# A change to a kernel

A Trainium2 kernel in raw Bass. Each change is traced through the code before it is run; then its result is given, and at the end why.

## The inputs

From the reference program:

~~~python
D_MODEL = 1024
BATCH = 1
SEQ = 256
DEPTH = 2
GRID_W = 64
CTX_LEN = 256
D_FF = 2816
MIX_W = D_MODEL
A_W = MIX_W // 2
B_W = MIX_W - A_W
GMLP_GROUPS = 4
GMLP_CH = A_W // GMLP_GROUPS
GMLP_CHUNK = 128
HGRN_HEADS = 4
HGRN_K = B_W // HGRN_HEADS
HGRN_V = B_W // HGRN_HEADS
HGRN_CHUNK = 64
IN_W = 2 * A_W + 5 * B_W
N_MOD = 9
EPS = 1e-6
POS_THETA = 10000.0
_first_inputs = first_inputs
_narrow_inputs = first_inputs
HEAD_DIM = 128
BLOCK = 128
NEG_INF = -1e30
RET_HEADS = D_MODEL // 256
RET_DK = 128
RET_DV = 256
RET_CHUNK = 128
RET_THETA = 10000.0
SWA_HEADS = D_MODEL // HEAD_DIM
SWA_KV_HEADS = 2
WINDOW = 128
T5_BUCKETS = 32
T5_MAX_DIST = 128
AX_HEADS = D_MODEL // HEAD_DIM
AX_KV_HEADS = 2
AX_THETA = 10000.0
D_FF_2 = 4 * D_MODEL
N_EVEN = (DEPTH + 1) // 2
N_ODD = DEPTH // 2
RET_Q = RET_HEADS * RET_DK
RET_V = RET_HEADS * RET_DV
SWA_Q = SWA_HEADS * HEAD_DIM
SWA_KV = SWA_KV_HEADS * HEAD_DIM
EVEN_IN = 2 * RET_Q + 2 * RET_V + SWA_Q + 2 * SWA_KV
def setup_inputs(seed=0):
    out = dict(first_inputs(seed))
    for name, value in second_inputs(seed + 1).items():
        if name != "x":
            out[name + "_2"] = value
    return out
def setup_inputs(seed=0):
    import zlib
    import numpy as np
    out = dict(_drawn_inputs(seed))
    spreads = {}
    factors = {'norm_mix_2': 3.181,
     'ret_norm_2': 8.0,
     'swa_q_norm_2': 8.0,
     'swa_k_norm_2': 8.0,
     'swa_sink_2': 8.0,
     't5_table_2': 4.087,
     'ax_q_norm_2': 8.0,
     'ax_k_norm_2': 8.0,
     'norm_mlp_2': 3.478}
    for name, (base, spread) in spreads.items():
        noise = np.random.default_rng([zlib.crc32(name.encode()), seed]).standard_normal(out[name].shape)
        drawn = base * np.exp(spread * noise) if base else spread * noise
        out[name] = __import__('jax').numpy.asarray(drawn.astype(out[name].dtype))
    for name, factor in factors.items():
        out[name] = (out[name] * factor).astype(out[name].dtype)
    return out
~~~

## The kernel

This version passes the check below. Parts that the changes do not touch are left out, as marked.

~~~python
from contextlib import ExitStack
import numpy as np
import concourse.bass as bass
from concourse import mybir
from concourse.alu_op_type import AluOpType as ALU
F32 = mybir.dt.float32
F32R = mybir.dt.float32r
U8 = mybir.dt.uint8
ACT = mybir.ActivationFunctionType
AXX = mybir.AxisListType.X
P = 128
D = 1024
KB = D // P
NL = 256
# ... lines 15 to 21 left out
LEVELS = 7
# ... lines 23 to 78 left out
    for this, after in zip(plan, plan[1:] + [dict(kind=None)]):
# ... lines 80 to 137 left out
class Tally:
    def __init__(self, eng):
        self.eng, self.n, self.squares = eng, {}, 0
    def at(self, sem):
        return self.n.get(id(sem), 0)
    def skip(self, sem, by=1):
        self.n[id(sem)] = self.at(sem) + by
    def take(self, sem, by=1):
        self.skip(sem, by)
        self.eng.wait_ge(sem, self.at(sem))
def build(nc, T):
    ctx = ExitStack()
    with ctx:
        base = [nc.sbuf_base + (-nc.sbuf_base) % 64]
        def place(name, shape, dt=F32, at=None):
            size = int(np.prod(shape[1:])) * (1 if dt == U8 else 4)
            if at is None:
                at = base[0]
# ... lines 156 to 158 left out
        def room(nbytes):
            at = base[0]
# ... lines 161 to 163 left out
        def sem(name):
            return ctx.enter_context(nc.semaphore(name))
        X = place("X", [P, KB, 512])
        aH, aG, aZ, aT = room(32768), room(32768), room(57344), room(8192)
        HH = place("HH", [P, KB, 512], F32R, aH)
        HL = place("HL", [P, KB, 512], F32R, aH + 16384)
# ... lines 170 to 172 left out
        WH = place("WH", [P, 2, KB, 256], F32R)
        WL = place("WL", [P, 2, KB, 256], F32R)
# ... lines 175 to 180 left out
        MC = place("MC", [P, 2, 8, P], F32R, aM)
        MEND = place("MEND", [P, 2, P], F32R, aM + 8192)
        MASK = place("MASK", [P, 8, P], U8)
        SMALL = place("SMALL", [P, 4, P])
        ident, ones, rot_ret, rot_ax = (SMALL[:, i, :] for i in range(4))
        PR = place("PR", [P, PRM_N])
        SC = place("SC", [P, KB, 2])
        MODS = place("MODS", [P, 9, KB, 2])
        MT = place("MT", [P, KB, 2])
        WS = place("WS", [P, 4, P])
# ... lines 191 to 205 left out
        V, I = Ztm[:, 0], Ztm[:, 3]
        KK = Ztm[:, 1:3]
        U, Q, OG = Zfm[:, 0], Zfm[:, 1], Zfm[:, 2]
        LF = [place("LF0", [P, 4, 512], F32, aZ), place("LF1", [P, 4, 512], F32, aZ + 32768)]
        GHI = place("GHI", [P, 2, 4, 512], F32R, aH)
        GLO = place("GLO", [P, 2, 4, 512], F32R, aH + 16384)
        E = [place("E0", [P, 8, P], F32, aZ), place("E1", [P, 8, P], F32, aZ + 4096)]
        KF = place("KF", [P, 2, 4, P], F32, aZ + 32768)
        KS = place("KS", [P, 4, P], F32, aZ + 32768 + 4096)
        KE = [place("KE0", [P, 4, P], F32, aZ + 32768 + 4096), place("KE1", [P, 4, P], F32, aZ + 32768 + 6144)]
        RSH = place("RSH", [P, 4, 512], F32, aZ)
        T8 = place("T8", [P, 4, 512], F32, aT)
        PS = place("PS", [P, 4, P], F32, aZ + 32768 + 6144)
        LK = place("LK", [P, LEVELS, P], F32, aT)
        RQ = place("RQ", [P, LEVELS, P], F32, aT + 3584)
        QHAT = place("QHAT", [P, 2, 2, P])
        STATE = [place("ST0", [P, 4, 4, P], F32, aG + 8192), place("ST1", [P, 4, 4, P], F32, aG + 16384 + 8192)]
        LB = [place("LBA", [P, 2, 2, 512], F32, aG + 8192), place("LBB", [P, 2, 2, 512], F32, aG + 16384 + 8192)]
        Z2 = place("Z2", [P, 36, NL], F32, aZ)
        VA = Z2[:, 8:16, :].rearrange("p (b c) t -> p b (c t)", b=2)
# ... lines 226 to 239 left out
        MODP = PSA[:, 7, 0:2 * ADA_UNITS]
        def bank(i):
            return PSA[:, i, :]
        scratch = nc.dram_tensor("scratch_bias", (HEADS, P * 513), F32, kind="Internal")
        w_landed = [sem("w_landed0"), sem("w_landed1")]
        hi_ready, lo_ready = sem("hi_ready"), sem("lo_ready")
        mm_done = sem("mm_done")
        bank_read = [sem("bank_read0"), sem("bank_read1")]
        ada_landed = [sem("ada_landed0"), sem("ada_landed1")]
        zada_landed, ada_done = [sem(f"zada_landed{i}") for i in range(7)], sem("ada_done")
        par_landed, sums_landed, x_landed = sem("par_landed"), sem("sums_landed"), sem("x_landed")
        hot_landed = sem("hot_landed")
        cond_ready = sem("cond_ready")
        t5_ready, brel_mm, brel_ready = sem("t5_ready"), sem("brel_mm"), sem("brel_ready")
        bias_stored, bias_landed = sem("bias_stored"), sem("bias_landed")
        x_ready = sem("x_ready")
        sq_ready, sq_used = sem("sq_ready"), sem("sq_used")
        var_ready, std_ready = sem("var_ready"), sem("std_ready")
        t_ready, hh_ready, h_ready = sem("t_ready"), sem("hh_ready"), sem("h_ready")
        gh_ready, gl_ready = sem("gh_ready"), sem("gl_ready")
        dve_chain, act_chain = sem("dve_chain"), sem("act_chain")
        dve_to_act, act_to_dve = sem("dve_to_act"), sem("act_to_dve")
        dve_to_pe, act_to_pe = sem("dve_to_pe"), sem("act_to_pe")
# ... lines 263 to 269 stand in the diff
        ke_ready, u_ready, state_ready = sem("ke_ready"), sem("u_ready"), sem("state_ready")
        mods_read = sem("mods_read")
        gate_made, gate_read = sem("gate_made"), sem("gate_read")
        block = ctx.enter_context(nc.Block())
        LO_CREDIT, BANK_CREDIT, GL_CREDIT = 4, 2, 2
        def repeat(eng, n, body, loop=True, first=0):
            if loop and n > first + 1:
                with eng.Fori(first, n) as i:
                    body(i)
            else:
                for i in range(first, n):
                    body(i)
        def streams(tokens):
            return [(0, slice(0, NL))] + ([(1, slice(NL, 2 * NL))] if tokens == 512 else [])
        def bc(ap, n):
# ... lines 285 to 302 left out
        CHAIN = [(0, 2, 3, False), (1, 3, 2, False), (0, 3, 0, True), (1, 2, 1, True), (0, 0, 1, True), (1, 1, 0, True)]
        @block.sync
        def _(sp):
# ... lines 306 to 378 left out
        def _(pe):
# ... lines 380 to 387 left out
            def ada_unit(u, buf, src):
                for kb in range(KB):
                    mm = pe.matmul(MODP[:, bass.ds(u * 2, 2)], src[:, buf, kb, :], SC[:, kb, :],
                                   start=(kb == 0), stop=(kb == KB - 1))
                mm.then_inc(ada_done, 1)
# ... lines 393 to 397 left out
            def fm_slot(slot, par, j, N, src_hi, src_lo, nk=KB, start=True, stop=True, each=None):
                for kb in range(nk):
# ... lines 400 to 402 left out
                    for m in range(2):
                        w = slice(P * m, P * m + P)
                        mm = three(bank(2 * par + m)[:, 0:N], WH[:, j, kb, w], WL[:, j, kb, w], src_hi(kb), src_lo(kb),
                                   start and kb == 0, stop and kb == nk - 1)
                return mm
            def tm_slot(slot, par, j, blocks, each=None):
                per = blocks // 2
                for r in range(per):
                    for kb in range(KB):
# ... lines 412 to 415 left out
                        for m in range(2):
                            tb = per * m + r
                            t = slice(P * tb, P * tb + P)
                            mm = three(bank(2 * par + m)[:, 256 * r:256 * r + 256], HH[:, kb, t], HL[:, kb, t],
# ... lines 420 to 426 left out
            def norm(ph):
                N = ph["tokens"]
# ... lines 429 to 440 left out
            def weights_phase(ph, normed, before):
# ... lines 442 to 452 left out
                def body(it):
                    for j in range(2):
# ... lines 455 to 459 left out
                        if tm:
                            mm = tm_slot(slot, j, j, tm, each)
                        elif kind == "down":
                            g_hi, g_lo = (G2H, G2L) if ph["gate"] is None else (GH, GL)
                            mm = fm_slot(slot, j, j, N, lambda kb: g_hi[:, kb, 0:N], lambda kb: g_lo[:, kb, 0:N],
                                         nk=ph["kin"], each=g_block if j == 0 else None)
                        else:
                            mm = fm_slot(slot, j, j, N, lambda kb: HH[:, kb, 0:N], lambda kb: HL[:, kb, 0:N], each=each)
                        mm.then_inc(mm_done, 1)
# ... lines 469 to 473 left out
                def body_of_two_slot_units(it):
                    for v in range(2):
                        pe.wait_ge(bank_read[v], it * 2 + (ph["unit"] + BANK_CREDIT))
                        for j in range(2):
                            mm = fm_slot(it * 4 + (ph["slot"] + 2 * v + j), v, j, NL, lambda kb: G2H[:, 8 * j + kb, :],
                                         lambda kb: G2L[:, 8 * j + kb, :], start=(j == 0), stop=(j == 1),
                                         each=(lambda kb: g_block(8 * j + kb)) if v == 0 else None)
                            mm.then_inc(mm_done, 1)
# ... lines 482 to 494 left out
            def spatial_gate(ph, i):
# ... lines 496 to 500 left out
                for g in ((0, 1, 2) if i == 4 else (3,)):
                    if g == 3:
                        pe.wait_ge(gate_read, ph["layer"] + 1)
                    for tb in range(ph["tokens"] // P):
                        mm = pe.matmul(bank(4 + g % 3)[:, P * tb:P * tb + P], V[:, tb, P * g:P * g + P], WS[:, g, :],
                                       start=True, stop=True)
                    mm.then_inc(pe_to_dve, 1)
            def mixer(ph):
                l = ph["layer"]
                tbs, N = (4, 512) if l == 0 else (2, 256)
                read_out(ph)
                def chain_args(i):
                    d, tb, _, _ = CHAIN[i]
# ... lines 514 to 516 left out
                    if i >= 2:
                        n.take(exp_ready)
                    pe.matmul(bank(b), MEND[:, d, :], GHI[:, d, tb, :], start=True, stop=False)
                    pe.matmul(bank(b), MEND[:, d, :], GLO[:, d, tb, :], start=False, stop=True)
                    one = slice(126, 128) if d == 0 else slice(0, 2)
                    for h in range(4):
                        c = slice(P * h, P * h + P)
                        out = bank(b + 1)[:, 2 * h:2 * h + 2]
                        pe.matmul(out, GHI[:, d, tb, c], MC[:, d, 7, one], start=True, stop=False)
                        mm = pe.matmul(out, GLO[:, d, tb, c], MC[:, d, 7, one], start=False, stop=True)
                    mm.then_inc(arg_ready, 1)
                def chain_update(i):
                    d, tb, _, _ = CHAIN[i]
                    if i >= 2:
                        n.take(state_ready)
                    n.take(ke_ready)
                    for h in range(4):
                        c = slice(P * h, P * h + P)
                        mm = pe.matmul(bank(3 * (i % 2) + 2)[:, c], KE[i % 2][:, h, :], I[:, tb, c], start=True, stop=True)
                    mm.then_inc(u_ready, 1)
                for i in range(len(CHAIN) + 1):
                    if i < len(CHAIN):
                        chain_args(i)
                    if i >= 1:
# ... lines 541 to 595 stand in the diff
                    column_sums(bank(h)[:, 0:N], N=N)
                n.skip(gl_ready, 8)
            def rotate(mat, blocks):
                for i in range(blocks // 2):
                    mm = pe.matmul(bank(i), mat, Z2[:, 2 * i:2 * i + 2, :], start=True, stop=True)
                mm.then_inc(pe_to_dve, 1)
            def retention(ph):
                rotate(rot_ret, 8)
                n.take(dve_to_pe)
                for h in range(4):
                    for s in range(2):
                        mm = pe.matmul(bank(4 + h)[:, NL * s:NL * s + NL], Z2[:, 4 + h, P * s:P * s + P], Z2[:, h, :],
                                       start=True, stop=True)
                    mm.then_inc(pe_to_dve, 1)
                for h in range(4):
                    n.take(dve_to_pe)
                    for e in range(2):
                        for s in range(2):
                            mm = pe.matmul(bank(h)[:, NL * e:NL * e + NL], VA[:, s, NL * h + P * e:NL * h + P * e + P],
                                           RP[:, h, NL * s:NL * s + NL], start=(s == 0), stop=(s == 1))
                    mm.then_inc(pe_to_act, 1)
                for h in range(4):
                    n.take(sq_ready)
                    for e in range(2):
                        mm = pe.matmul(bank(4 + h // 2)[:, NL * (h % 2):NL * (h % 2) + NL], ones,
                                       S2[:, n.squares % 2, NL * e:NL * e + NL], start=(e == 0), stop=(e == 1))
                    mm.then_inc(sq_used, 1)
                    n.squares += 1
                n.skip(gl_ready, 4)
            def attention(ph):
# ... lines 626 to 635 left out
                for h in range(HEADS):
                    for b in range(2):
                        mm = pe.matmul(bank(h)[:, NL * b:NL * b + NL], Z2[:, q0 + h, P * b:P * b + P],
                                       Z2[:, k0 + h // 4, :], start=True, stop=True)
                    if h % 4 == 3:
                        mm.then_inc(pe_to_dve, 1)
                n.take(dve_to_pe)
                for h in range(HEADS):
                    if h >= 4:
                        n.take(kf_ready)
                    for jb in range(2):
                        for b in range(2):
                            mm = pe.transpose(bank(h % 4)[:, NL * jb + P * b:NL * jb + P * b + P],
                                              SB_[:, h, b, P * jb:P * jb + P], ident)
                    mm.then_inc(kt_ready, 1)
                n.take(kf_ready, 4)
                for h in range(HEADS):
                    for jb in range(2):
                        mm = pe.matmul(bank(4 + h // 2)[:, NL * (h % 2):NL * (h % 2) + NL],
                                       Z2[:, v0 + jb, P * (h // 4):P * (h // 4) + P], PT[:, h, NL * jb:NL * jb + NL],
                                       start=(jb == 0), stop=(jb == 1))
                    if h % 2:
                        mm.then_inc(o_ready, 1)
# ... lines 659 to 696 left out
        def _(act):
            n = Tally(act)
            def link(ins):
                ins.then_inc(act_chain, 1)
                n.take(act_chain)
# ... lines 702 to 720 left out
            def norm(ph):
                N = ph["tokens"]
# ... lines 723 to 745 left out
            def ffn_up(ph):
                N = ph["tokens"]
                u0 = ph["unit"] + BANK_CREDIT
                def body(it):
# ... lines 750 to 754 left out
                    for m in range(2):
                        act.wait_ge(bank_read[1], it * 2 + (u0 + m + 1))
                        act.activation(blk(GH, it * 2 + m, slice(0, N)), T2[:, m, 0:N], ACT.Copy).then_inc(gh_ready, 1)
# ... lines 758 to 788 left out
            def w_in(ph):
# ... lines 790 to 792 left out
                for i in range(14):
                    after_slot(ph, i // 2, i % 2, 2)
                    j, which = i % 2, i // 2
                    for m in range(2):
                        b = bank(2 * j + m)
                        if which in (0, 2, 3, 4):
                            per = token_major(ph, i) // 2
                            out = Ztm[:, {0: 0, 2: 1, 3: 2, 4: 3}[which], per * m:per * m + per, 256 * j:256 * j + 256]
                            ins = act.activation(out, b[:, 0:256 * per].rearrange("p (a f) -> p a f", a=per),
                                                 ACT.Copy if which else ACT.Gelu_apprx_tanh)
                        else:
                            dst, f = {1: (U, ACT.Gelu_apprx_tanh), 5: (Q, ACT.Silu), 6: (OG, ACT.Silu)}[which]
# ... lines 805 to 807 left out
            def in_proj(ph):
                for i in range(ph["slots"]):
                    after_slot(ph, i // 2, i % 2, 2)
                    j = i % 2
                    for m in range(2):
                        b = bank(2 * j + m)[:, 0:NL]
                        if ph["kind"] == "in_even" and 4 <= i < 8:
                            ins = act.activation(VA[:, m, 256 * (i - 4):256 * (i - 3)], b, ACT.Copy)
                        else:
                            silu = ph["kind"] == "in_even" and 8 <= i < 12
                            ins = act.activation(Z2[:, 2 * i + m, :], b, ACT.Silu if silu else ACT.Copy)
                        ins.then_inc(bank_read[j], 1)
            def prepare(ph, i):
                l, N = ph["layer"], ph["tokens"]
                if i == 2:
                    vs = VS[:, 0:4 * (N // P)]
                    n.take(dve_to_act)
                    act.activation(vs, vs, ACT.Sqrt).then_inc(act_to_dve, 1)
                if i in (5, 6):
                    for g in ((0, 1) if i == 5 else (2, 3)):
                        n.take(dve_to_act)
                        act.activation(GH[:, g, 0:N], T2[:, g % 2, 0:N], ACT.Copy).then_inc(gh_ready, 1)
                if i == 7 and l == 1:
                    n.take(dve_to_act)
                    act.activation(LB[0][:], LB[0][:], ACT.Exp).then_inc(act_to_dve, 1)
                    n.take(dve_to_act)
                    act.activation(LB[1][:, :, 0, :], LB[1][:, :, 0, :], ACT.Ln).then_inc(act_to_dve, 1)
                    n.take(dve_to_act)
                    act.activation(LB[0][:, :, 1, :], LB[0][:, :, 1, :], ACT.Ln).then_inc(act_to_dve, 1)
                if i in (8, 9):
# ... lines 838 to 840 left out
                    link(act.activation(LF[d][:], KK[:, d], ACT.Abs))
                    link(act.activation(LF[d][:], LF[d][:], ACT.Exp, scale=-1.0))
                    act.activation(LF[d][:], LF[d][:], ACT.Ln, bias=1.0).then_inc(act_to_dve, 1)
                if i == 10:
                    for d in range(2):
                        n.take(dve_to_act)
                        act.activation(KK[:, d], KK[:, d], ACT.Exp).then_inc(act_to_dve, 1)
                if i in (11, 12) and l == 1:
                    n.take(dve_to_act)
                    link(act.activation(T8[:], T8[:], ACT.Exp))
                    act.activation(T8[:], T8[:], ACT.Ln, bias=1.0).then_inc(act_to_dve, 1)
            def mixer(ph):
                l = ph["layer"]
                tbs, N = (4, 512) if l == 0 else (2, 256)
                read_out(ph)
                for d in range(2):
                    n.take(dve_to_act)
                    act.activation(GHI[:, d], LF[d][:], ACT.Copy).then_inc(act_to_dve, 1)
                for i, (d, tb, _, _) in enumerate(CHAIN):
                    b = 3 * (i % 2)
                    n.take(arg_ready)
                    if i == 0:
                        n.take(dve_to_act)
                    if i >= 2:
                        n.take(u_ready)
                    one = 1 if d == 0 else 0
# ... lines 867 to 891 stand in the diff
                for h in range(4):
                    n.take(var_ready)
                    act.activation(RSH[:, h, 0:N], RSH[:, h, 0:N], ACT.Sqrt).then_inc(std_ready, 1)
                for h in range(4):
                    n.take(dve_to_act)
                    act.activation(GH[:, 4 + h, 0:N], T2[:, h % 2, 0:N], ACT.Copy).then_inc(gh_ready, 1)
            def retention(ph):
                act.wait_ge(bc_landed, 32)
                link(act.activation(LG[:, 1, :], LG[:, 0, :], ACT.Abs))
                link(act.activation(LG[:, 1, :], LG[:, 1, :], ACT.Exp, scale=-1.0))
                act.activation(LG[:, 1, :], LG[:, 1, :], ACT.Ln, bias=1.0).then_inc(act_to_dve, 1)
                n.take(dve_to_act)
                act.activation(DK[:], DK[:], ACT.Exp).then_inc(act_to_dve, 1)
                for h in range(4):
                    n.take(pe_to_act)
                    act.activation(RY[:, 2 * h:2 * h + 2, :], bank(h).rearrange("p (e t) -> p e t", e=2), ACT.Copy)\
                        .then_inc(act_to_dve, 1)
                    square(512, bank(h))
                n.take(dve_to_act)
                act.activation(RRS[:], RRS[:], ACT.Sqrt).then_inc(act_to_dve, 1)
                for i in range(4):
                    n.take(dve_to_act)
                    act.activation(G2H[:, 2 * i:2 * i + 2, :], RY[:, 2 * i:2 * i + 2, :], ACT.Copy).then_inc(gh_ready, 1)
            def attention(ph):
# ... lines 916 to 920 left out
                act.activation(RS10[:], RS10[:], ACT.Sqrt).then_inc(act_to_dve, 1)
                n.take(dve_to_act)
                if even:
                    act.activation(SM[:, 2, :], SM[:, 2, :], ACT.Exp)
                for h in range(HEADS):
                    for b in range(2):
                        i = 2 * h + b
                        ins = act.activation(SB_[:, h, b, :], SB_[:, h, b, :], ACT.Exp, bias=SM[:, 1, i:i + 1],
                                             accum_out=SM[:, 3, i:i + 1])
                ins.then_inc(act_to_dve, 1)
                for h in range(HEADS):
                    n.take(kt_ready)
                    act.activation(PT[:, h, :], bank(h % 4), ACT.Copy).then_inc(kf_ready, 1)
                for i in range(4):
                    n.take(o_ready)
                    act.activation(G2H[:, g0 + 2 * i:g0 + 2 * i + 2, :], bank(4 + i).rearrange("p (a t) -> p a t", a=2),
                                   ACT.Copy).then_inc(gh_ready, 1)
            def setup(ph):
                act.wait_ge(sums_landed, 16)
                act.activation(MC[:], SUMS[:, 0:2048].rearrange("p (d v t) -> p d v t", d=2, v=8), ACT.Copy)
                act.activation(MEND[:], SUMS[:, 2048:2304].rearrange("p (d t) -> p d t", d=2), ACT.Copy)
# ... lines 942 to 958 left out
        def _(dve):
            n = Tally(dve)
            def link(ins):
                ins.then_inc(dve_chain, 1)
                n.take(dve_chain)
# ... lines 964 to 987 left out
            def inverse_rms(src, dst, width, signal, ready):
                dve.tensor_scalar(dst, src, 1.0 / width, EPS, ALU.mult, ALU.add).then_inc(signal, 1)
                n.take(ready)
                link(dve.reciprocal(dst, dst))
            def norm(ph):
# ... lines 993 to 1020 left out
                dve.wait_ge(gl_ready, n.at(gl_ready))
# ... lines 1022 to 1056 left out
            def ffn_up(ph):
                N = ph["tokens"]
# ... lines 1059 to 1075 left out
            def mlp_up(ph):
                u0, g0, l0 = ph["unit"] + BANK_CREDIT, n.at(gh_ready), n.at(gl_ready)
                def body(it):
                    for j in range(2):
                        after_slot(ph, it, j, 2)
                        c = slice(256 * j, 256 * j + 256)
                        for m in range(2):
                            dve.wait_ge(bank_read[j], it * 2 + (u0 + m + 1))
                            dve.wait_ge(gl_ready, it * 4 + (l0 + 2 * j + m - 3))
                            dve.tensor_tensor(T2[:, m, c], S2[:, m, c], S2[:, m, c], ALU.mult).then_inc(dve_to_act, 1)
                        for m in range(2):
                            b = it * 4 + (2 * j + m)
                            dve.wait_ge(gh_ready, it * 4 + (g0 + 2 * j + m + 1))
                            rest(blk(G2L, b, slice(0, NL)), T2[:, m, c], blk(G2H, b, slice(0, NL))).then_inc(gl_ready, 1)
# ... lines 1090 to 1118 left out
            def prepare(ph, i):
                l, N = ph["layer"], ph["tokens"]
                tbs = N // P
                if i == 2:
# ... lines 1123 to 1129 left out
                    dve.tensor_tensor(v3, v3, cols(vs, P), ALU.mult).then_inc(dve_to_pe, 1)
                if i in (5, 6):
# ... lines 1132 to 1134 left out
                    for g in ((0, 1) if i == 5 else (2, 3)):
# ... lines 1136 to 1143 left out
                        dve.tensor_tensor(t, t, U[:, g, 0:N], ALU.mult).then_inc(dve_to_act, 1)
# ... lines 1145 to 1151 left out
                if i in (8, 9):
# ... lines 1153 to 1155 left out
                    dve.tensor_tensor(KK[:, d], LF[d][:], KK[:, d], ALU.subtract).then_inc(dve_to_act, 1)
                if i == 10:
                    n.take(act_to_dve, 2)
                if i in (10, 11, 12) and l == 1:
# ... lines 1160 to 1163 left out
                    if i < 12:
# ... lines 1165 to 1170 left out
                        link(dve.tensor_tensor(KK[:, d], KK[:, d], bc(LB[0][:, d, 0, :], 4), ALU.mult))
            def lower_bounds():
# ... lines 1173 to 1177 left out
                n.take(act_to_dve)
# ... lines 1179 to 1181 left out
                dve.tensor_tensor(p0, p0, a, ALU.mult)
                link(dve.tensor_tensor(p1, p1, a, ALU.mult))
                link(dve.tensor_tensor(b, p0, p1, ALU.add))
                link(dve.tensor_tensor(b, b, p0, ALU.subtract))
                dve.tensor_scalar(p0, b, -1.0, 1.0, ALU.mult, ALU.add)
                dve.tensor_scalar(a, b, TINY, None, ALU.max).then_inc(dve_to_act, 1)
                n.take(act_to_dve)
                link(dve.tensor_scalar(p1, b, 0.0, NEG, ALU.is_le, ALU.mult))
                link(dve.tensor_tensor(a, a, p1, ALU.add))
                dve.tensor_scalar(p1, p0, TINY, None, ALU.max).then_inc(dve_to_act, 1)
                n.take(act_to_dve)
                link(dve.tensor_scalar(b, p0, 0.0, NEG, ALU.is_le, ALU.mult))
                link(dve.tensor_tensor(b, b, p1, ALU.add))
            def mixer(ph):
                l = ph["layer"]
                tbs, N = (4, 512) if l == 0 else (2, 256)
                read_out(ph)
                dve.engine_nop().then_inc(dve_to_act, 2)
                for d in range(2):
                    n.take(act_to_dve)
                    rest(GLO[:, d], LF[d][:], GHI[:, d]).then_inc(dve_to_pe, 1)
                dve.engine_nop().then_inc(dve_to_act, 1)
                def decayed(i):
                    d, tb, _, _ = CHAIN[i]
                    n.take(exp_ready)
                    ke = KE[i % 2][:].rearrange("p h f -> p (h f)")
                    dve.tensor_tensor(ke, ke, KK[:, d, tb, :], ALU.mult).then_inc(ke_ready, 1)
                def update(i):
                    d, tb, into, enters = CHAIN[i]
                    n.take(u_ready)
                    b = bank(3 * (i % 2) + 2)
                    for h in range(4):
                        c = b[:, P * h:P * h + P]
                        if enters:
                            ins = dve.scalar_tensor_tensor(STATE[d][:, into, h, :], STATE[d][:, tb, h, :],
                                                           DEC[:, d, tb, h:h + 1], c, ALU.mult, ALU.add)
                        else:
                            ins = dve.tensor_copy(STATE[d][:, into, h, :], c)
                    ins.then_inc(state_ready, 1)
                    n.take(state_ready)
                decayed(0)
                for i in range(len(CHAIN)):
                    if i + 1 < len(CHAIN):
                        decayed(i + 1)
                    update(i)
                def halves(x, v):
                    return x.rearrange("p (a two m) -> p a two m", two=2, m=1 << v)
# ... lines 1229 to 1242 stand in the diff
                            for v in range(4 * half, min(4 * half + 4, LEVELS)):
                                if half:
                                    next(picks, None)
                                e = halves(E[d][:, v, :], v)
                                dve.tensor_tensor(halves(LK[:, v, :], v)[:, :, k_half, :], e[:, :, k_half, :],
# ... lines 1248 to 1255 stand in the diff
                def pick(step):
                    h = step % 4
                    b = 2 if h % 2 else 4
                    for v in range(8):
                        if v:
                            n.take(dve_chain)
# ... lines 1262 to 1278 stand in the diff
                n.take(sq_used, 4)
                for h in range(4):
                    dve.tensor_scalar(RSH[:, h, 0:N], bank(h)[:, 0:N], 1.0 / P, EPS, ALU.mult, ALU.add).then_inc(var_ready, 1)
                def head(h):
                    n.take(std_ready)
                    link(dve.reciprocal(RSH[:, h, 0:N], RSH[:, h, 0:N]))
                    if h >= 2:
                        dve.wait_ge(gl_ready, n.at(gl_ready) - 1)
                    t = T2[:, h % 2, 0:N]
                    gg = PRM["g_hgrn"] + 4 * l + h
                    link(dve.scalar_tensor_tensor(t, Q[:, h, 0:N], PR[:, gg:gg + 1], RSH[:, h, 0:N], ALU.mult, ALU.mult))
                    dve.tensor_tensor(t, t, OG[:, h, 0:N], ALU.mult).then_inc(dve_to_act, 1)
                def lower(h):
                    n.take(gh_ready)
                    rest(GL[:, 4 + h, 0:N], T2[:, h % 2, 0:N], GH[:, 4 + h, 0:N]).then_inc(gl_ready, 1)
# ... lines 1294 to 1299 left out
                dve.wait_ge(gl_ready, n.at(gl_ready))
            def rope(blocks, rot, c, s):
                n.take(pe_to_dve)
                z = Z2[:, 0:blocks, :]
                dve.tensor_tensor(rot[:], PSA[:, 0:blocks // 2, :].rearrange("p a (b t) -> p (a b) t", b=2),
                                  bc(TAB[:, s:s + NL], blocks), ALU.mult)
                link(dve.tensor_tensor(z, z, bc(TAB[:, c:c + NL], blocks), ALU.mult))
                dve.tensor_tensor(z, z, rot[:], ALU.add).then_inc(dve_to_pe, 1)
            def retention(ph):
                dve.wait_ge(tab_landed, 16)
                n.take(act_to_dve)
                link(dve.scalar_tensor_tensor(LG[:, 2, :], LG[:, 0, :], 0.0, LG[:, 1, :], ALU.min, ALU.subtract))
                for h in range(4):
                    link(dve.tensor_scalar(DK[:, h, :], TAB[:, 1024:1536], LG[:, 2, h:h + 1], None, ALU.mult))
                    ins = dve.scalar_tensor_tensor(DK[:, h, :], TAB[:, 1536:2048], LG[:, 2, 4 + h:5 + h], DK[:, h, :],
                                                   ALU.mult, ALU.add)
                ins.then_inc(dve_to_act, 1)
                rope(8, ROT8, 0, NL)
                n.take(act_to_dve)
                for h in range(4):
                    n.take(pe_to_dve)
                    dve.scalar_tensor_tensor(RP[:, h, :], bank(4 + h), float(P) ** -0.5, DK[:, h, :], ALU.mult, ALU.mult)\
                        .then_inc(dve_to_pe, 1)
                n.take(act_to_dve, 4)
# ... lines 1324 to 1326 left out
                inverse_rms(sums, rrs, 2 * P, dve_to_act, act_to_dve)
                for b in range(KB):
                    g = PRM["g_ret"] + b
                    ins = dve.scalar_tensor_tensor(RY[:, b, :], RY[:, b, :], PR[:, g:g + 1], RRS[:, b // 2, :],
                                                   ALU.mult, ALU.mult)
                link(ins)
                for i in range(4):
                    c = slice(2 * i, 2 * i + 2)
                    dve.tensor_tensor(RY[:, c, :], RY[:, c, :], Z2[:, 16 + 2 * i:18 + 2 * i, :], ALU.mult).then_inc(dve_to_act, 1)
                for i in range(4):
                    c = slice(2 * i, 2 * i + 2)
# ... lines 1338 to 1341 left out
            def attention(ph):
# ... lines 1343 to 1376 left out
                dve.tensor_scalar(SM[:, 1, :], SM[:, 0, :], -1.0, None, ALU.mult).then_inc(dve_to_act, 1)
# ... lines 1378 to 1381 left out
                dve.tensor_tensor(s16, s16, cols(SM[:, 4, :], NL), ALU.mult).then_inc(dve_to_pe, 1)
# ... lines 1383 to 1409 left out
def kernel(**inputs):
# ... lines 1411 to 1476 left out
    T = {k[3:]: nc.dram_tensor(k, v.shape, mybir.dt.from_np(v.dtype), kind="ExternalInput").ap() for k, v in arrays.items()}
    T["out"] = nc.dram_tensor("out_0", (D, NL), F32, kind="ExternalOutput").ap()
# ... lines 1479 to 1481 left out
~~~

## The check

Each version is built for the chip and then run in the instruction-level simulator with its race detector on. The run must end, and the outputs must be finite and agree with the reference within bounds. A version can fail by a data race, a semaphore race, a deadlock, NaN or inf, wrong values, a read of memory that it has not written, or a refusal by the build. The simulator fills memory that was never written with NaN and refuses most reads of bytes that still belong to an earlier tile.

## Change 1, to the kernel above

~~~diff
--- before.py
+++ after.py
@@ -263,7 +263,7 @@
         pe_to_dve, pe_to_act = sem("pe_to_dve"), sem("pe_to_act")
         ws_landed, lb_landed, tab_landed = sem("ws_landed"), sem("lb_landed"), sem("tab_landed")
         bc_landed, out_done = sem("bc_landed"), sem("out_done")
-        arg_ready, exp_ready, e_used = sem("arg_ready"), sem("exp_ready"), sem("e_used")
+        arg_ready, exp_ready = sem("arg_ready"), sem("exp_ready")
         lr_ready, lr_used = sem("lr_ready"), sem("lr_used")
         ps_ready, kt_ready, kf_ready = sem("ps_ready"), sem("kt_ready"), sem("kf_ready")
         o_ready, o_read = sem("o_ready"), sem("o_read")
@@ -541,55 +541,61 @@
                         chain_update(i - 1)
                 n.take(exp_ready, 2)
                 n.take(state_ready, 2)
-                for tb in range(tbs):
-                    t = slice(P * tb, P * tb + P)
-                    if tb:
-                        n.take(o_read)
+                def k_transposed(tb):
                     for d in range(2):
                         for h in range(4):
-                            mm = pe.transpose(bank(6 if d == 0 else 3)[:, P * h:P * h + P], KK[:, d, tb, P * h:P * h + P],
-                                              ident)
+                            mm = pe.transpose(bank(4 + d)[:, P * h:P * h + P], KK[:, d, tb, P * h:P * h + P], ident)
                         mm.then_inc(kt_ready, 1)
-                    def level_args(s):
-                        h, d = s // 2, s % 2
-                        if tb or s:
+                def level_args(step, half):
+                    tb, h = step // 4, step % 4
+                    c = slice(P * h, P * h + P)
+                    for d in range(2):
+                        if step or half:
                             n.take(exp_ready)
-                        c = slice(P * h, P * h + P)
-                        for half in range(2):
-                            r = MC[:, d, 4 * half:4 * half + 4, :]
-                            pe.matmul(bank(half), GHI[:, d, tb, c], r, start=True, stop=False)
-                            mm = pe.matmul(bank(half), GLO[:, d, tb, c], r, start=False, stop=True)
-                        mm.then_inc(arg_ready, 1)
-                    def scores(h):
-                        b = 2 if h % 2 else 4
-                        for v in range(LEVELS):
-                            if v % 4 == 0:
-                                n.take(lr_ready)
-                            mm = pe.matmul(bank(b + v // 4)[:, P * (v % 4):P * (v % 4) + P], LK[:, v, :], RQ[:, v, :],
-                                           start=True, stop=True)
-                            if v == 3:
-                                mm.then_inc(lr_used, 1)
-                        pe.matmul(bank(b + 1)[:, 3 * P:4 * P], KS[:, h, :], Q[:, h, t], start=True, stop=True)\
-                            .then_inc(lr_used, 1)
-                    def output(h):
-                        n.take(ps_ready)
-                        out = bank(6)[:, P * h:P * h + P]
-                        sides = [d for d in range(2) if (d, tb) not in ((0, 2), (1, 3))]
-                        pe.matmul(out, I[:, tb, P * h:P * h + P], PS[:, h, :], start=True, stop=False)
-                        for d in sides:
-                            mm = pe.matmul(out, STATE[d][:, tb, h, :], QHAT[:, h % 2, d, :], start=False,
-                                           stop=(d == sides[-1]))
-                        mm.then_inc(o_ready, 1)
-                    level_args(0)
-                    level_args(1)
-                    for h in range(4):
-                        if h < 3:
-                            level_args(2 * h + 2)
-                            level_args(2 * h + 3)
-                        scores(h)
-                        if h >= 1:
-                            output(h - 1)
-                    output(3)
+                        r = MC[:, d, 4 * half:4 * half + 4, :]
+                        pe.matmul(bank(d), GHI[:, d, tb, c], r, start=True, stop=False)
+                        pe.matmul(bank(d), GLO[:, d, tb, c], r, start=False, stop=True).then_inc(arg_ready, 1)
+                def scores(step, half):
+                    h, b = step % 4, (2 if step % 2 else 4)
+                    n.take(lr_ready)
+                    for v in range(4 * half, min(4 * half + 4, LEVELS)):
+                        mm = pe.matmul(bank(b + half)[:, P * (v % 4):P * (v % 4) + P], LK[:, v, :], RQ[:, v, :],
+                                       start=True, stop=True)
+                    if half:
+                        mm = pe.matmul(bank(b + 1)[:, 3 * P:4 * P], KS[:, h, :], Q[:, h, P * (step // 4):P * (step // 4) + P],
+                                       start=True, stop=True)
+                    mm.then_inc(lr_used, 1)
+                def output(step):
+                    tb, h = step // 4, step % 4
+                    if h == 0 and tb:
+                        n.take(o_read)
+                    n.take(ps_ready)
+                    out = bank(6)[:, P * h:P * h + P]
+                    sides = [d for d in range(2) if (d, tb) not in ((0, 2), (1, 3))]
+                    pe.matmul(out, I[:, tb, P * h:P * h + P], PS[:, h, :], start=True, stop=False)
+                    for d in sides:
+                        mm = pe.matmul(out, STATE[d][:, tb, h, :], QHAT[:, h % 2, d, :], start=False,
+                                       stop=(d == sides[-1]))
+                    mm.then_inc(o_ready, 1)
+                steps = 4 * tbs
+                k_transposed(0)
+                level_args(0, 0)
+                level_args(0, 1)
+                for step in range(steps):
+                    more, turn = step + 1 < steps, step % 4 == 3
+                    if more:
+                        level_args(step + 1, 0)
+                    scores(step, 0)
+                    if more and turn:
+                        output(step - 1)
+                        k_transposed(step // 4 + 1)
+                    if more:
+                        level_args(step + 1, 1)
+                    scores(step, 1)
+                    if step and not (more and turn):
+                        output(step - 1)
+                output(steps - 1)
+                n.take(exp_ready)
                 n.take(exp_ready)
                 n.take(o_read)
                 for h in range(4):
@@ -867,25 +873,29 @@
                     act.activation(KE[i % 2][:], bank(b).rearrange("p (h f) -> p h f", h=4), ACT.Exp)
                     act.activation(DEC[:, d, tb, :], bank(b + 1)[:, one:8:2], ACT.Exp).then_inc(exp_ready, 1)
                 n.skip(u_ready, 2)
-                for tb in range(tbs):
+                def k_copy():
                     n.take(kt_ready, 2)
-                    act.activation(KF[:, 0], bank(6).rearrange("p (h f) -> p h f", h=4), ACT.Copy).then_inc(act_to_dve, 1)
-                    for s in range(8):
-                        n.take(arg_ready)
-                        if s >= 2:
-                            if s % 2:
-                                n.take(lr_ready, 2)
-                            else:
-                                n.take(e_used)
-                        for half in range(2):
-                            ins = act.activation(E[s % 2][:, 4 * half:4 * half + 4, :],
-                                                 bank(half).rearrange("p (v f) -> p v f", v=4), ACT.Exp)
-                        ins.then_inc(exp_ready, 1)
-                    n.take(e_used)
-                    n.take(lr_ready, 2)
+                    act.activation(KF[:, 0], bank(4).rearrange("p (h f) -> p h f", h=4), ACT.Copy).then_inc(act_to_dve, 1)
+                def copy_out(tb):
                     n.take(o_ready, 4)
                     act.activation(Q[:, :, P * tb:P * tb + P], bank(6).rearrange("p (h f) -> p h f", h=4), ACT.Copy)\
                         .then_inc(o_read, 1)
+                k_copy()
+                for step in range(4 * tbs):
+                    for half in range(2):
+                        if step % 4:
+                            n.take(lr_ready)
+                        for d in range(2):
+                            n.take(arg_ready)
+                            act.activation(E[d][:, 4 * half:4 * half + 4, :], bank(d).rearrange("p (v f) -> p v f", v=4),
+                                           ACT.Exp).then_inc(exp_ready, 1)
+                        if step % 4 == 1 and step > 1 and half == 0:
+                            copy_out(step // 4 - 1)
+                    if step % 4 == 3:
+                        n.take(lr_ready, 2)
+                        if step + 1 < 4 * tbs:
+                            k_copy()
+                copy_out(tbs - 1)
                 n.take(o_read, tbs)
                 for h in range(4):
                     square(N, Q[:, h, 0:N])
@@ -1229,14 +1239,15 @@
                 def build(step, picks):
                     tb, h = step // 4, step % 4
                     q = Q[:, h, P * tb:P * tb + P]
-                    if step >= 2:
-                        n.take(o_ready)
-                    n.take(exp_ready, 2)
-                    for d in range(2):
-                        dve.tensor_tensor(QHAT[:, h % 2, d, :], E[d][:, 7, :], q, ALU.mult)
                     for half in range(2):
+                        n.take(exp_ready, 2)
                         if step >= 1:
                             n.take(lr_used)
+                        if half:
+                            if step >= 2:
+                                n.take(o_ready)
+                            for d in range(2):
+                                dve.tensor_tensor(QHAT[:, h % 2, d, :], E[d][:, 7, :], q, ALU.mult)
                         for d in range(2):
                             kf = KF[:, d, h, :]
                             k_half, q_half = (0, 1) if d == 0 else (1, 0)
@@ -1248,8 +1259,6 @@
                                                   halves(kf, v)[:, :, k_half, :], ALU.mult)
                                 ins = dve.tensor_tensor(halves(RQ[:, v, :], v)[:, :, q_half, :], e[:, :, q_half, :],
                                                         halves(q, v)[:, :, q_half, :], ALU.mult)
-                            if half and d == 0:
-                                ins.then_inc(e_used, 1)
                         ins.then_inc(lr_ready, 1)
                     for _ in picks:
                         pass
@@ -1262,17 +1271,21 @@
                         ins = dve.copy_predicated(PS[:, h, :], MASK[:, v, :], bank(b + v // 4)[:, P * (v % 4):P * (v % 4) + P])
                         ins.then_inc(dve_chain if v < 7 else ps_ready, 1)
                         yield
-                for tb in range(tbs):
+                def k_copy(used):
                     n.take(kt_ready, 2)
-                    link(dve.tensor_copy(KF[:, 1], bank(3).rearrange("p (h f) -> p h f", h=4)))
+                    link(dve.tensor_copy(KF[:, 1], bank(5).rearrange("p (h f) -> p h f", h=4)))
                     n.take(act_to_dve)
+                    if used:
+                        dve.wait_ge(lr_used, n.at(lr_used) + 2)
                     link(dve.tensor_tensor(KS[:], KF[:, 0], KF[:, 1], ALU.add))
-                    for h in range(4):
-                        step = 4 * tb + h
-                        build(step, pick(step - 1) if h else iter(()))
-                    dve.wait_ge(lr_used, n.at(lr_used) + 2)
-                    for _ in pick(4 * tb + 3):
-                        pass
+                k_copy(False)
+                for step in range(4 * tbs):
+                    build(step, pick(step - 1) if step else iter(()))
+                    if step % 4 == 3 and step + 1 < 4 * tbs:
+                        k_copy(True)
+                dve.wait_ge(lr_used, n.at(lr_used) + 2)
+                for _ in pick(4 * tbs - 1):
+                    pass
                 n.skip(lr_used, 2)
                 n.skip(o_ready, 2)
                 n.take(o_read, tbs)
~~~

### Trace

1. The diff, hunk by hunk.
 - Semaphores: `e_used` goes.
 - PE: K transposes move from banks 6 and 3 to 4 and 5. `level_args(step, half)` uses bank d instead of bank half. `scores` runs per half on banks 2/3 or 4/5. One pipeline covers all token blocks, with `output` one step late and `o_read` taken in `output`.
 - ACT: KF[0] comes from bank 4, E is filled per half and direction, and `copy_out` is delayed.
 - DVE `build`: `exp_ready` is taken per half, and `o_ready` plus QHAT move to half 1.
 - DVE outer loop: KF[1] comes from bank 5, and `k_copy(used)` waits before KS. `pick` of a block's last step now runs inside the next block's first `build`.

2. Entry. Do banks 4 and 5 still belong to the chain? Odd chain trips use banks 3, 4, 5: ACT reads 3 and 4, DVE reads 5. `chain_args` and `chain_update` take four each of `exp_ready` and `state_ready` for i=2..5. `n.take(exp_ready, 2)` and `n.take(state_ready, 2)` bring both to six before `k_transposed(0)`. KS and PS alias KE0 and KE1, but DVE took all six `u_ready` counts in `update`, so PE has finished reading KE. E0/E1 lie over LF0 and KF over LF1. DVE's `rest` reads of LF were signalled by `dve_to_pe` ahead of the chain, whose results gate `kt_ready` and the new `arg_ready`.

3. First trips. PE transposes into 4 and 5 (`kt_ready` 2), then level_args(0,0) into banks 0 and 1. Level_args(0,1) takes `exp_ready` once per d. ACT emits d=0 then d=1, so the first take frees bank 0 and the second bank 1. Scores(0,0) writes bank 4: has the K copy left it? It takes `lr_ready` 1 from build(0,0). DVE issues that after `k_copy`, which took `kt_ready` (2), linked its bank 5 copy, and took `act_to_dve` for ACT's bank 4 copy. Both banks are free.

4. E reuse without `e_used`. ACT at step s with s%4 nonzero takes one `lr_ready` per half, so E half h of step s follows build(s-1,h). QHAT reads `E[d][:, 7, :]`, which is in half 1; its multiplications now sit in half 1 after the second `exp_ready` pair and ahead of that half's `lr_ready`. Steps 1..3 take six and the `step % 4 == 3` branch takes two, so ACT holds 8 before `k_copy` and step 4. That also protects KF[0] from build(3). The Trainium skill's VectorE and PSUM pages give DVE a strict FIFO with a pipeline flush between operations, so the `lr_ready` on the last product stands for the earlier reads.

5. LK/RQ. build(1,0) takes `lr_used` 1, which is scores(0,0); build(1,1) takes 2, scores(0,1). Each half is rewritten only after the matmuls that read it. Both directions are written within one half before `lr_ready`, so PE gets complete tiles.

6. Score banks and picks. In `build`, picks advance only after the half-1 `lr_used` take. In build(1) that value is 2, so both halves of scores(0) exist. Scores(2,0) reuses bank 4: output(0), at the end of PE step 1, already took `ps_ready` 1, meaning pick(0) ended. Scores(5,0) reuses bank 2: output(3) at the end of step 4 took `ps_ready` 4. All reuse is ordered.

7. The block turn, step 3. PE runs level_args(4,0), scores(3,0), output(2), k_transposed(1), level_args(4,1), scores(3,1). Could the transposes overwrite scores that pick(2) reads in banks 4/5? Output(2) takes `ps_ready` 3 first, the signal of pick(2)'s v=7, and earlier picks are linked by `dve_chain`. Output(2) needs the end of build(3), which needs `lr_used` 6, output(1), and the exps of (3,1). All were issued by PE step 2, so no cycle arises there.

8. Continuing the turn: could `k_copy` hang? DVE after build(3) waits `kt_ready` 4, then ACT's copy, then `lr_used` 6+2=8, scores(3,1). PE must first pass level_args(4,1), which needs ACT's (4,0) exps. ACT reaches them after `lr_ready` 8 and its own copy, with no need of the new KS. Scores(3,1) needs `lr_ready` 8, already given. So DVE proceeds, and KS is overwritten only after its last reader. Scores(4,0) on bank 4 waits for `lr_ready` 9, after both copies.

9. `copy_out` and bank 6. ACT issues copy_out(0) after (5,0) and waits for `o_ready` 4. Output(3) lies at the end of PE step 4 behind level_args(5,1), which needs exps (5,0); these precede `copy_out` on ACT. Those exps need `lr_ready` 9, build(4,0). Build(4,1) needs output(2), already done. The circle is open. Output(4) takes `o_read` before writing bank 6. Are Q columns of block 0 still read when overwritten? build(3) and scores(3) precede output(3), and PE matmuls complete in program order.

10. QHAT and PS. build(s,1) takes `o_ready` s-1, so output(s-2) has finished with that QHAT slot. Pick(4) in build(5) begins after `o_ready` 4, so PS[0..3] have been read. PS is fully covered by the seven levels plus diagonal, if the unseen mask loading is as in the passing code. Bank 6 holds one open accumulation group at a time, so a `start` clearing the bank's bits harms no unfinished group.

11. Counts, layer 0 (16 steps).
 - `exp_ready` 64: DVE takes 64; PE takes 62 plus the two final lines.
 - `arg_ready`: 64 and 64.
 - `lr_ready` 32: PE 32; ACT 4×8=32.
 - `lr_used` 32: DVE 30 plus skip 2.
 - `o_ready` 16: DVE 14 plus skip 2; ACT 16.
 - `ps_ready`: 16.
 - `kt_ready`: 8 on both readers.
 - `o_read` 4: PE 3+1. ACT copies out at steps 5, 9, 13 and the end.
 Layer 1 has 8 steps: copies at step 5 and the end, `o_read` 1+1, `lr_used` 14+2. Everything balances.

12. `dve_chain` interleaving. A `link` between two picks would miscount, but `for _ in picks` drains before `k_copy`, and printed `build` lines contain no link. The v=7 pick takes the last chain count.

13. Tail. Step 15 runs both scores, output(14), output(15). Final pick(15) waits for `lr_used` 32. Column sums write banks 0..3 after the last exps and after `ps_ready` 16, so pick(15) has left banks 2/3. RSH over E comes after DVE took every exp and `o_read`. No remaining use of `e_used` is printed; omitted lines cannot be checked.

14. Weighing. No printed access lacks an ordering line, and no wait cycle was found. The riskiest new access is the transpose into banks 4/5 in mid-pipeline; `n.take(ps_ready)` in output(2) before it, and `lr_ready` before scores(4,0), close both sides. The forecast is a pass.

Verdict before the run: it passes the check (chance of passing: 89 in 100).

### Result

The version passed the check.

## Why change 1 passed

A near version deadlocked:

~~~text
DeadlockException: Deadlock detected!
simulate(): machine quiescent with 41 timeline(s) still parked — deadlock:
  core 0 I-14736: parked on SemWait { wait: SyncWait { sync_type: semaphore, id: 157, ant_name: Some("o_ready"), wait_mode: sem_ge_imm, wait_value: Some(4), wait_reg: None }, receive_overhead_ns: 8 }
  core 0 I-18555: parked on SemWait { wait: SyncWait { sync_type: semaphore, id: 151, ant_name: Some("exp_ready"), wait_mode: sem_ge_imm, wait_value: Some(28), wait_reg: None }, receive_overhead_ns: 11 }
[cut]
~~~

From that version to this one:

~~~diff
--- before.py
+++ after.py
@@ -890,10 +890,10 @@
                             act.activation(E[d][:, 4 * half:4 * half + 4, :], bank(d).rearrange("p (v f) -> p v f", v=4),
                                            ACT.Exp).then_inc(exp_ready, 1)
+                        if step % 4 == 1 and step > 1 and half == 0:
+                            copy_out(step // 4 - 1)
                     if step % 4 == 3:
                         n.take(lr_ready, 2)
                         if step + 1 < 4 * tbs:
                             k_copy()
-                    if step % 4 == 0 and step:
-                        copy_out(step // 4 - 1)
                 copy_out(tbs - 1)
                 n.take(o_read, tbs)
~~~

The fragile place is ACT's blocking `copy_out` inside the exp loop. `copy_out(0)` takes `o_ready` 4, which `output(3)` gives. PE issues `output(3)` at the end of its step 4, behind `level_args(step + 1, 1)`, i.e. `level_args(5, 1)`, which takes the two counts of exps (5,0). ACT must therefore emit those before it blocks. `if step % 4 == 1 and step > 1 and half == 0:` does that: exps (5,0) precede `copy_out(0)`. Besides `arg_ready` from `level_args(5, 0)`, which PE has already passed by then, they need only `lr_ready` 9 from build(4,0).

In the near version `if step % 4 == 0 and step:` put the copy after exps (4,1). By then `exp_ready` stood at 6 + 20 = 26. ACT waited for `o_ready` 4, and PE, in `level_args(5, 1)` with `scores(4, 1)` still to come before `output(3)`, for 27. That is the cycle. The printed wait for `o_ready` 4 is likely ACT's. The wait for `exp_ready` 28 is likely DVE's two-count take in build(5,0), a victim of the cycle; PE's own wait is in the cut part or not shown.

The deciding rule comes from the code: each engine's stream blocks at a wait, so the increments that wait depends on must not lie behind it. The pass covers the simulator; a chip run is not run.

The trace in hindsight. The forecast was right. Step 9 decided it: it put `output(3)` behind `level_args(5, 1)`, saw that "these precede `copy_out` on ACT", and that is exactly the order the near version lacked. Its numbers recount: `o_ready` 4, `lr_ready` 9, and output(2) for build(4,1). Step 11's totals also recount (64, 32, 30 + 2, 14 + 2, 8, 4).

Step 10 rested on mask lines that are left out, and step 13 on unseen uses of `e_used`; the result settles both for the simulator. Step 4 leaned on DVE completing in order; a simulator pass does not settle that for a chip.

To carry over. When a software pipeline is restaged across engines, check for each blocking copy-out which matmul signals it and what that engine must pass first; the exps which that earlier call waits for must be issued before the copy-out on its own engine.
